# A change to a kernel

A Trainium2 kernel in Tile. Each change is traced through the code before it is run; then its result is given, and at the end why.

## The inputs

From the reference program:

~~~python
D_MODEL = 1024
BATCH = 1
SEQ = 512
DEPTH = 2
N_A = DEPTH // 2
N_B = DEPTH - N_A
N_HEADS = 16
HEAD_DIM = D_MODEL // N_HEADS
CONV_W = 31
FFN_DIM = 2816
FFN_CONV_W = 3
PLE_DIM = 256
Q_BLOCK = 128
LN_EPS = 1e-5
DN_ALPHA = (2.0 * DEPTH) ** 0.25
DN_BETA = (8.0 * DEPTH) ** -0.25
DEPTH_2 = 1
HEAD_DIM_2 = 64
ROPE_DIM = HEAD_DIM_2 // 4
ROPE_THETA = 500000.0
DIFF_HEADS = 4
DIFF_V_DIM = 2 * HEAD_DIM_2
NSA_HEADS = 8
NSA_KV_HEADS = 2
NSA_GROUP = NSA_HEADS // NSA_KV_HEADS
N_BRANCH = 3
CMP_BLOCK = 32
CMP_STRIDE = 16
CMP_HIDDEN = 4 * HEAD_DIM_2
SEL_BLOCK = 64
SEL_TOP_N = 16
WINDOW = 512
D_FF = 2816
SEL_Q_CHUNK = 64
MIX_WIDTH = DIFF_HEADS * DIFF_V_DIM + NSA_HEADS * HEAD_DIM_2
IN_SIZES = (DIFF_HEADS * 2 * HEAD_DIM_2, DIFF_HEADS * 2 * HEAD_DIM_2, DIFF_HEADS * DIFF_V_DIM,
            NSA_HEADS * HEAD_DIM_2) + (NSA_KV_HEADS * HEAD_DIM_2,) * 6 + (NSA_HEADS * N_BRANCH,)
IN_WIDTH = sum(IN_SIZES)
EPS = 1e-6
NEG_INF = -1e30
FORCE_SCORE = 1e9
def setup_inputs(seed=0):
    out = dict(first_inputs(seed))
    for name, value in second_inputs(seed + 1).items():
        if name != "x":
            out[name + "_2"] = value
    return out
def setup_inputs(seed=0):
    import zlib
    import numpy as np
    out = dict(_drawn_inputs(seed))
    spreads = {}
    factors = {'a_pw1_b': 4.302,
     'a_ln_g': 4.801,
     'a_ln_b': 4.452,
     'ffn_conv_b': 6.452,
     'lambda_k2_2': 40.875,
     'cmp_pe_k_2': 25.554,
     'a_pw2_b': 3.458}
    for name, (base, spread) in spreads.items():
        noise = np.random.default_rng([zlib.crc32(name.encode()), seed]).standard_normal(out[name].shape)
        drawn = base * np.exp(spread * noise) if base else spread * noise
        out[name] = jnp.asarray(drawn.astype(out[name].dtype))
    for name, factor in factors.items():
        out[name] = (out[name] * factor).astype(out[name].dtype)
    return out
~~~

## The kernel

This version passes the check below. Parts that the changes do not touch are left out, as marked.

~~~python
import math
from contextlib import ExitStack, contextmanager
import numpy as np
import concourse.bass as bass
import concourse.tile as tile
from concourse import mybir
from concourse.masks import make_identity
from concourse._compat import with_exitstack
F32 = mybir.dt.float32
F32R = mybir.dt.float32r
BF16 = mybir.dt.bfloat16
AF = mybir.ActivationFunctionType
OP = mybir.AluOpType
AX = mybir.AxisListType
P = 128
S = 512
D = 1024
F = 2816
ND = D // P
WCOLS = 4 * 264
# ... lines 21 to 26 stand in the diff
LN_EPS = 1e-5
EPS = 1e-6
A = (0, 256)
B = (256, 512)
FULL = (0, 512)
VEC = {}
def _vec_cols():
    at = 0
    for name, n in (
        ("pw1_b", 16), ("dw_w", ND * CONV_W), ("dw_b", ND), ("aln_g", ND), ("aln_b", ND),
        ("pw2_b", ND), ("mix_g0", ND), ("mix_g1", ND), ("mix_b0", ND), ("mix_b1", ND),
        ("fcw0", 3 * NF), ("fcw1", 3 * NF), ("fcb0", NF), ("fcb1", NF),
        ("ffn_g0", ND), ("ffn_g1", ND), ("ffn_b0", ND), ("ffn_b1", ND),
        ("f1pre", ND), ("f1post", ND), ("mpre", ND), ("mpost", ND), ("f2pre", ND), ("f2post", ND),
        ("subln", 1),
    ):
        VEC[name] = at
        at += n
    return at
NVEC = _vec_cols()
@with_exitstack
def body(ctx: ExitStack, tc: tile.TileContext, ins, outs, stop=99):
    nc = tc.nc
    PSUM = bass.MemoryType.PSUM
    cst = ctx.enter_context(tc.tile_pool(name="cst", bufs=1))
    wst = ctx.enter_context(tc.tile_pool(name="wst", bufs=3))
    wsp = ctx.enter_context(tc.tile_pool(name="wsp", bufs=NW))
    resp = ctx.enter_context(tc.tile_pool(name="res", bufs=1))
    tmp = ctx.enter_context(tc.tile_pool(name="tmp", bufs=2))
    class Pools:
        mm = z = zt = aux = more = nrm = None
        extra = turn = 0
    @contextmanager
    def banks(mm, aux, z=0, zt=0):
        with ExitStack() as es:
            for t, n in (("aux", aux), ("zt", zt), ("mm", mm), ("z", z)):
                if n:
                    setattr(Pools, t, es.enter_context(tc.tile_pool(name=f"ps_{t}", bufs=n, space=PSUM, reuse_waits="tile")))
            yield
    def bank(kind, name):
        return getattr(Pools, kind).tile([P, S], F32, name=name, tag=kind)
    @contextmanager
    def more_weights(n):
        with tc.tile_pool(name="wx", bufs=n, reuse_waits="tile") as Pools.more:
            Pools.extra, Pools.turn = n, 0
# ... lines 72 to 74 left out
    def dense():
        with banks(mm=6, aux=2), tc.tile_pool(name="nrm", bufs=2, reuse_waits="tile") as Pools.nrm:
            yield
    def sbuf(name):
        return tc.tile_pool(name=name, bufs=1, reuse_waits="tile")
    def mmps(name):
        return bank("mm", name)
    def zps(name):
        return bank("z", name)
    def auxps(name):
        return bank("aux", name)
    def wload(src, nk=8, eng=None, place=None):
# ... lines 87 to 89 left out
        if place:
            h, l = place
        else:
            pool = wsp if Pools.turn % (NW + Pools.extra) < NW else Pools.more
            Pools.turn += 1
            h = pool.tile([P, WCOLS], F32R, name="wh", tag="wh")
            l = pool.tile([P, WCOLS], F32R, name="wl", tag="wl")
        nc.scalar.activation(h[:, :n], w[:, :n], AF.Copy)
        (eng or nc.vector).tensor_sub(l[:, :n], w[:, :n], h[:, :n])
        return tuple(t[:, :n].rearrange("p (k b) -> p k b", k=nk) for t in (h, l))
    def gemm(acc, w, xs, c=FULL, k0=0, start=True, stop=True):
        h, l = w
        s = slice(*c)
# ... lines 103 to 107 left out
    def split(dst, src, c=FULL, eng=None):
        s = slice(*c)
        nc.scalar.activation(dst[0][:, s], src[:, s], AF.Copy)
        (eng or nc.vector).tensor_sub(dst[1][:, s], src[:, s], dst[0][:, s])
# ... lines 112 to 116 left out
    ident = cst.tile([P, P], F32, name="ident")
    make_identity(nc, ident)
# ... lines 119 to 130 left out
    def rstd_cols(var, out):
        nc.gpsimd.tensor_tensor(out, var, neghalf[:, :2], op=OP.pow)
    class LayerNorm:
        def __init__(self, ys, c):
            self.ys, self.c, self.s = ys, c, slice(*c)
# ... lines 136 to 145 left out
        def shift(self, y):
            if self.n == 0:
                yr = Pools.nrm.tile([P, 256], F32R, name="yr", tag="yr", bufs=1)
                nc.scalar.activation(yr, y, AF.Copy)
                cp = auxps("cshift")
                nc.tensor.matmul(cp[:, :256], ones_r, yr, start=True, stop=True)
                self.cs = Pools.nrm.tile([P, 256], F32, name="cs", tag="cs")
                nc.scalar.activation(self.cs, cp[:, :256], AF.Copy)
        def more(self, m, y):
            if self.n == 0:
                self.first = m
                nc.scalar.activation(self.s2, y, AF.Square)
            else:
                if self.n == 1:
                    nc.gpsimd.tensor_add(self.s1, self.ys[self.first][:, self.s], y)
# ... lines 161 to 166 left out
        def finish(self):
            tp = auxps("stat")
            for i in range(4):
                s = (self.s1, self.s2)[i // 2][:, i % 2 * P:(i % 2 + 1) * P]
                nc.tensor.matmul(tp[:, i:i + 1], s, inv[:, 1:2], start=i == 0, stop=i == 3, skip_group_check=True)
            mq = tmp.tile([P, 4], F32, name="mq", tag="mq")
            nc.vector.tensor_copy(mq, tp[:, :4])
            var = tmp.tile([P, 2], F32, name="var", tag="var")
            nc.vector.tensor_mul(var, mq[:, 0:2], mq[:, 0:2])
            nc.vector.scalar_tensor_tensor(var, mq[:, 2:4], LN_EPS, var, op0=OP.add, op1=OP.subtract)
            nc.vector.tensor_scalar_max(var, var, LN_EPS)
            rs = tmp.tile([P, 2], F32, name="rs", tag="rs")
            rstd_cols(var, rs)
            bp = auxps("bcast")
            for i in range(2):
                nc.tensor.transpose(bp[:, i * P:(i + 1) * P], mq[:, i:i + 1].to_broadcast([P, P]), ident)
            for i in range(2):
                nc.tensor.transpose(bp[:, (2 + i) * P:(3 + i) * P], rs[:, i:i + 1].to_broadcast([P, P]), ident)
            self.bc = tmp.tile([P, 2, 256], F32, name="bc", tag="bc")
            nc.scalar.activation(self.bc, bp.rearrange("p (a b) -> p a b", a=2), AF.Copy)
# ... lines 187 to 207 left out
    def rms_rows(s2, nb, i, bc):
        tp = auxps("stat")
        for j in range(nb):
            nc.tensor.matmul(tp[:, j:j + 1], s2[:, j * P:(j + 1) * P], inv[:, i:i + 1], start=j == 0, stop=j == nb - 1,
                             skip_group_check=True)
        st = tmp.tile([P, 4], F32, name="st", tag="st")
# ... lines 214 to 221 left out
    def rms_to_res(rn, g, after):
        bc = tmp.tile([P, 256], F32, name="rb", tag="bc")
# ... lines 224 to 229 left out
    class Rows:
        bc, by = None, None
# ... lines 232 to 236 left out
    def new_rows(c):
        if c is A:
            Rows.bc = resp.tile([P, S], F32, name="rows", tag="rows")
            Rows.by = {}
    def res_then_x(rn, g_post, g_pre):
        new_rows(rn.c)
        nx = RMSNorm(res, rn.c, nc.gpsimd)
# ... lines 244 to 248 left out
    def ln_then_x(ln, g, b, g_pre):
        new_rows(ln.c)
        ln.finish()
        nx = RMSNorm(res, ln.c, nc.gpsimd)
# ... lines 253 to 258 left out
    def tail(src, xs, evac, norm, after, nk=8, lag=8):
        na, nb = norm(A), norm(B)
        ws = {}
        for m in range(ND - lag):
            ps = mmps("pt")
# ... lines 264 to 267 left out
        for n, c in ((na, A), (nb, B)):
            for m in range(ND - lag, ND):
                if c is A:
                    ws[m] = wload(src(m), nk)
                ps = mmps("pt")
# ... lines 273 to 285 left out
    def conformer():
# ... lines 287 to 290 left out
        with more_weights(1), sbuf("conv") as cp:
            hp = [cp.tile([P, 30 + S], F32, name=f"hp{m}", tag=f"hp{m}") for m in range(ND)]
            ys = [cp.tile([P, S], F32, name=f"y{m}", tag=f"y{m}") for m in range(ND)]
            for m in range(ND):
                nc.gpsimd.memset(hp[m][:, :30], 0.0)
                pa, pg = mmps("pa"), mmps("pg")
# ... lines 297 to 302 left out
            def conv_pe(m, c, st=None):
                st = {} if st is None else st
                a0, a1 = c
                if st:
                    hh, hl, ds = st["h"]
                else:
                    hh, hl, ds = st["h"] = conv_pe_parts(m)
# ... lines 310 to 318 left out
            def conv_pe_parts(m):
                hh = cp.tile([P, 30 + S], F32R, name="hh", tag="hh", bufs=2)
                hl = cp.tile([P, 30 + S], F32R, name="hl", tag="hl", bufs=2)
# ... lines 322 to 378 left out
    def conformer_out():
        def evac(m, ps, c):
# ... lines 381 to 384 left out
    def ffn(i, after):
        with ExitStack() as es:
# ... lines 387 to 418 left out
                             fp.tile([P, S], F32R, name="hl", tag="hl", bufs=10))
# ... lines 420 to 427 left out
            for m in range(ND):
                pg, pp = mmps("pg"), mmps("pp")
# ... lines 430 to 435 left out
            def evac(m, ps, c):
# ... lines 437 to 439 left out
            for k0, k1 in ((0, 6), (6, 14)):
# ... lines 441 to 443 left out
                for m in range(ND):
                    po = mmps("po")
# ... lines 446 to 452 left out
    def sticks():
        with more_weights(2), sbuf("att") as ap:
# ... lines 455 to 463 left out
            os_ = res
# ... lines 465 to 469 left out
            def project(m, cs=(FULL,), st=None):
                st = {} if st is None else st
                for c in cs:
# ... lines 473 to 475 left out
                        qk[m] = [(ap.tile([P, S], F32R, name="ah", tag=f"{t}h", bufs=3),
                                  ap.tile([P, S], F32R, name="al", tag=f"{t}l", bufs=3)) for t in "qk"]
                    for i in range(2):
                        ps = mmps("pqk")
                        gemm(ps, st["w"][i], xs, c)
                        h, l = qk[m][i]
                        sc = 0.125 if i == 0 else 1.0
# ... lines 483 to 488 left out
            def values(m, jjs=(0, 1), st=None):
# ... lines 490 to 493 left out
                for jj in jjs:
                    pv = mmps("pv")
                    for j2 in range(2):
                        j = 2 * jj + j2
                        js = slice(j * P, (j + 1) * P)
# ... lines 499 to 506 left out
                    dst = vv[m][:, 2 * jj:2 * jj + 2]
# ... lines 508 to 512 left out
            def att_tile(n):
                return ap.tile([P, S], F32R, name=n, tag=n, bufs=8)
            UNITS = (((2, 0, 256),), ((1, 0, 128), (3, 384, 384)), ((0, 0, 0),))
            WIDTH = (256, 512, 512)
            def head(m, b):
                rows = slice(64 * b, 64 * b + 64)
                (qh, ql), (kh, kl) = ((h[rows], l[rows]) for h, l in qk[m])
                zs, Ls = [], {}
                for u, n in zip(UNITS, WIDTH):
                    z = zps("z")
                    for j, at, q0 in u:
                        js = slice(j * P, (j + 1) * P)
                        o = z[:, at:at + S - q0]
                        nc.tensor.matmul(o, kh[:, js], qh[:, q0:], start=at == 0, stop=False, skip_group_check=True)
                        nc.tensor.matmul(o, kh[:, js], ql[:, q0:], start=False, stop=False, skip_group_check=True)
                        nc.tensor.matmul(o, kl[:, js], qh[:, q0:], start=False, stop=True, skip_group_check=True)
                    zs.append(z)
                    e = tmp.tile([P, S], F32, name="e", tag="sg")
                    nc.scalar.activation(e[:, :n], z[:, :n], AF.Abs)
                    nc.scalar.activation(e[:, :n], e[:, :n], AF.Exp, scale=-1.0)
                    nc.scalar.activation(e[:, :n], e[:, :n], AF.Ln, bias=1.0)
                    nc.vector.scalar_tensor_tensor(e[:, :n], z[:, :n], 0.0, e[:, :n], op0=OP.max, op1=OP.add)
                    for j, at, q0 in u:
                        keep_later(e[:, at:at + P])
# ... lines 537 to 539 left out
                    for j, at, q0 in u:
                        Ls[j] = (lh, ll, at, q0)
                pav = auxps("pav")
                nmm = 0
                for u, n, z in zip(UNITS, WIDTH, zs):
                    for j, at, q0 in u:
                        for j2 in range(3, j - 1, -1):
                            lh, ll, at2, q2 = Ls[j2]
                            w = tri if j2 == j else ones
                            o = z[:, at + q2 - q0:at + S - q0]
                            for l in (lh, ll):
                                nc.tensor.matmul(o, w, l[:, at2:at2 + S - q2], start=False, stop=True, skip_group_check=True)
                    a = tmp.tile([P, S], F32, name="a", tag="ct")
                    nc.scalar.activation(a[:, :n], z[:, :n], AF.Exp)
                    for j, at, q0 in u:
                        keep_later(a[:, at:at + P])
                    ah, al = att_tile("ath"), att_tile("atl")
                    nc.vector.tensor_copy(ah[:, :n], a[:, :n])
                    nc.vector.tensor_sub(al[:, :n], a[:, :n], ah[:, :n])
                    for j, at, q0 in u:
                        w = vv[m][:, j, m % 2, 128 * b:128 * b + 128]
                        for t in (ah, al):
                            nc.tensor.matmul(pav[:, q0:], w, t[:, at:at + S - q0], start=nmm == 0, stop=nmm == 7,
                                             skip_group_check=True)
                            nmm += 1
                other = tmp.tile([P, S], F32, name="other", tag="bc")
                orow = slice(64 - 64 * b, 128 - 64 * b)
                nc.scalar.activation(other[rows], pav[orow], AF.Copy)
                nc.vector.tensor_add(os_[m][rows], pav[rows], other[rows])
            st = [project(0, (A,)), project(1, (A,)), values(0, (0,))]
            project(0, (B,), st[0])
            project(1, (B,), st[1])
            values(0, (1,), st[2])
            for m in range(ND):
                with tc.high_priority(offset=PRIO):
                    for b in range(2):
                        head(m, b)
# ... lines 577 to 580 left out
            for m in range(ND):
                x = tmp.tile([P, S], F32, name="x", tag="ct")
                nc.vector.tensor_add(x, xs[m][0], xs[m][1])
                split(xs[m], os_[m])
                nc.scalar.activation(res[m], x, AF.Copy, scale=ALPHA)
    def sticks_out(after):
        def evac(m, ps, c):
            c = slice(*c)
            nc.vector.tensor_add(res[m][:, c], res[m][:, c], ps[:, c])
        tail(lambda m: ins["wo"][m], xs, evac, lambda c: LayerNorm(res, c), after)
    def swiglu(n, after):
        with ExitStack() as es:
# ... lines 593 to 595 left out
            def up(f, c=FULL, st=None):
                st = {} if st is None else st
                s = slice(*c)
                if not st:
                    st["w"] = wload(ins[f"{n}_gate"][f]), wload(ins[f"{n}_up"][f])
                    hs[f] = (fp.tile([P, S], F32R, name="hh", tag="hh", bufs=9),
                             fp.tile([P, S], F32R, name="hl", tag="hl", bufs=9))
                pg, pu = mmps("pg"), mmps("pu")
                gemm(pg, st["w"][0], xs, c)
                gemm(pu, st["w"][1], xs, c)
                ct = tmp.tile([P, S], F32, name="ct", tag="ct")[:, :c[1] - c[0]]
                nc.vector.tensor_mul(ct, pg[:, s], Rows.bc[:, s])
                nc.scalar.activation(ct, ct, AF.Silu)
                nc.gpsimd.tensor_mul(ct, ct, Rows.bc[:, s])
                nc.vector.tensor_mul(ct, ct, pu[:, s])
                nc.scalar.activation(hs[f][0][:, s], ct, AF.Copy)
                nc.vector.tensor_sub(hs[f][1][:, s], ct, hs[f][0][:, s])
                return st
            st = [up(f, A) for f in range(HEAD)]
            for f in range(HEAD):
                up(f, B, st[f])
            f = HEAD
            for k0, k1 in ((0, 6), (6, 14)):
# ... lines 619 to 621 left out
                for m in range(ND):
                    po = mmps("po")
                    gemm(po, wload(ins[f"{n}_down"][m][:, k0:k1], k1 - k0), [hs[k] for k in range(k0, k1)])
                    if k0 == 0:
                        nc.scalar.activation(acc[m], po, AF.Copy)
                    else:
                        nc.vector.tensor_add(acc[m], acc[m], po)
# ... lines 629 to 631 left out
            def evac(m, ps, c):
                c = slice(*c)
                nc.vector.tensor_add(acc[m][:, c], acc[m][:, c], ps[:, c])
            tail(lambda m: ins[f"{n}_down"][m][:, 14:22], [hs[k] for k in range(14, 22)], evac,
                 lambda c: RMSNorm(acc, c), after)
    def mixer():
        with sbuf("mix") as mp:
            os_ = [mp.tile([P, S], F32, name=f"o{m}", tag=f"o{m}") for m in range(ND)]
            rope = mp.tile([P, 2, S], F32, name="rope")
            nc.sync.dma_start(rope, ins["rope"])
            for s in (slice(*A), slice(*B)):
                nc.vector.tensor_mul(rope[:, :, s], rope[:, :, s], Rows.bc[:, s].unsqueeze(1).to_broadcast([P, 2, 256]))
            swapf = tmp.tile([P, P], F32, name="swapf", tag="ct")
            nc.sync.dma_start(swapf, ins["swap"])
            swap = mp.tile([P, P], F32R, name="swap")
            nc.scalar.activation(swap, swapf, AF.Copy)
            cmaskf = tmp.tile([P, 2, 4, 32], F32, name="cmaskf", tag="sg")
            nc.sync.dma_start(cmaskf, ins["cmask"])
            cmask = mp.tile([P, 2, 4, 32], BF16, name="cmask")
            nc.vector.tensor_copy(cmask, cmaskf)
            identb = mp.tile([P, P], BF16, name="identb")
            nc.vector.tensor_copy(identb, ident)
            negf = tmp.tile([P, P], F32, name="negf", tag="bc")
            nc.gpsimd.memset(negf, 0.0)
            nc.gpsimd.affine_select(out=negf, in_=negf, pattern=[[-1, P]], compare_op=OP.is_ge, fill=-1e30,
                                    base=0, channel_multiplier=1)
            negb = mp.tile([P, P], BF16, name="negb")
            nc.vector.tensor_copy(negb, negf)
            lam4 = mp.tile([64, 4], F32, name="lam4")
            nc.sync.dma_start(lam4, ins["lam"])
            lamp = mp.tile([64, 2], F32, name="lamp")
            nc.vector.tensor_mul(lamp, lam4[:, 0:2], lam4[:, 2:4])
            ones64 = tmp.tile([64, P], F32, name="ones64", tag="bc")
            nc.gpsimd.memset(ones64, 1.0)
            pl = auxps("pl")
            nc.tensor.matmul(pl[:, :2], ones64, lamp, start=True, stop=True)
            lame = mp.tile([P, 2], F32, name="lame")
            nc.scalar.activation(lame, pl[:, :2], AF.Exp)
            nlam = mp.tile([P, 1], F32, name="nlam")
            nc.vector.tensor_sub(nlam, lame[:, 1:2], lame[:, 0:1])
# ... lines 672 to 689 stand in the diff
                u = tmp.tile([P, S], F32, name="u", tag="sg")[:, :n]
# ... lines 691 to 711 stand in the diff
                        wh, wl = (w[:, k % 4, :] for w in ws[k // 4])
                        xh, xl = xs[k]
                        nc.tensor.matmul(o, xh[:, t], wh, start=k == 0, stop=False)
# ... lines 715 to 783 stand in the diff
                vh, vl = st["v"]
# ... lines 785 to 801 stand in the diff
                hs = slice(h % 2 * P, (h % 2 + 1) * P)
                for j, q0, ah, al in turned(p0):
                    for w, a in ((vhl["v"][0], ah), (vhl["v"][0], al), (vhl["v"][1], ah)):
                        nc.tensor.matmul(pav[:, q0:], w[:, j, hs], a, start=n == 0, stop=n == 11,
                                         skip_group_check=True)
                        n += 1
                o = os_[h]
                nc.scalar.activation(o, pav, AF.Copy)
                sq = tmp.tile([P, S], F32, name="osq", tag="ct")
                nc.scalar.activation(sq, o, AF.Square)
                bc = tmp.tile([P, S], F32, name="obc", tag="bc")
                rms_rows(sq, 4, 0, bc)
# ... lines 814 to 826 stand in the diff
                nc.gpsimd.memset(xp[:, :, 256:264], 0.0)
                xr = tmp.tile([P, S], F32, name="xr", tag="ct")
                nc.vector.tensor_mul(xr, ps, Rows.bc)
                for g in range(2):
                    src = xr[64 * g:64 * g + 64].rearrange("p (n two) -> p two n", two=2)
                    for par in range(2):
                        nc.scalar.activation(xp[64 * par:64 * par + 64, g, :256], src[:, par], AF.Copy)
# ... lines 834 to 840 stand in the diff
                    nc.scalar.activation(hl[:, :, 0], st, AF.Copy)
                    nc.vector.tensor_sub(hl[:, :, 1], st, hl[:, :, 0])
                    wh, wl = wload(ins["cw1"][i, k0 // 4], 4)
                    for k in range(4):
                        lhs = hl[:, k].rearrange("p a b -> p (a b)")
                        nc.tensor.matmul(ph[:, :256], lhs, wh[:, k], start=k0 + k == 0, stop=False)
                        nc.tensor.matmul(ph[:, :256], lhs, wl[:, k], start=False, stop=k0 + k == 15)
                hid = tmp.tile([P, 256], F32, name="hid", tag="ct")
# ... lines 849 to 855 stand in the diff
                for f in range(2):
                    if i == 0:
                        nc.tensor.matmul(po[:, :64], w2[:, f], ge[:, f], start=f == 0, stop=f == 1)
                    else:
                        nc.tensor.matmul(po[:64, :64], ge[:, f], w2[:, f, :64], start=f == 0, stop=f == 1)
                if i == 0:
                    kf = tmp.tile([P, 64], F32, name="kf", tag="ge", bufs=1)
                    nc.gpsimd.memset(kf, 0.0)
                    for g in range(2):
                        nc.scalar.activation(kf[64 * g:64 * g + 64, 32 * g:32 * g + 32],
                                             po[64 * g:64 * g + 64, 32 * g:32 * g + 32], AF.Copy)
                    nc.scalar.activation(kcd[0], kf, AF.Copy)
                    nc.vector.tensor_sub(kcd[1], kf, kcd[0])
                else:
# ... lines 870 to 877 stand in the diff
                    for b, t in enumerate((vs, vw)):
                        for g, h0 in ((0, 0), (1, 64)):
                            src = pv[:, b * P + g * 64:b * P + g * 64 + 64]
                            hi, lo = t[:, j, g, h0:h0 + 64], t[:, j, g, 64 - h0:128 - h0]
# ... lines 882 to 888 stand in the diff
                for i in range(4):
                    qsl = slice(i * P, (i + 1) * P)
                    o = zc[:, i * 64:i * 64 + 64]
                    nc.tensor.matmul(o, q[0][:, qsl], kcd[0], start=i == 0, stop=False, skip_group_check=True)
                    nc.tensor.matmul(o, q[0][:, qsl], kcd[1], start=False, stop=False, skip_group_check=True)
                    nc.tensor.matmul(o, q[1][:, qsl], kcd[0], start=False, stop=True, skip_group_check=True)
                sc = tmp.tile([P, 4, 2, 32], F32, name="sc", tag="sg")
                flat = sc.rearrange("p i g c -> p (i g) c")
                nc.vector.tensor_add(sc, zc[:, :256].rearrange("p (i g c) -> p i g c", i=4, g=2),
                                     cmask[:, 0].unsqueeze(2).to_broadcast([P, 4, 2, 32]))
# ... lines 899 to 905 stand in the diff
                nc.vector.tensor_scalar_max(sm, sm, 0.5)
                nc.vector.reciprocal(sm, sm)
# ... lines 908 to 964 stand in the diff
            v1 = diff_v(1)
            t3 = diff_qk(3)
            first(diff, 2, t2, v1)
# ... lines 968 to 984 stand in the diff
                return
            for m in range(ND):
                split(xs[m], os_[m])
    def mixer_out(after):
        with sbuf("mixo") as mp:
            acc = [mp.tile([P, S], F32, name=f"acc{m}", tag=f"acc{m}") for m in range(ND)]
            def evac(m, ps, c):
                c = slice(*c)
                nc.scalar.activation(acc[m][:, c], ps[:, c], AF.Copy)
            tail(lambda m: ins["wout"][m], xs, evac, lambda c: RMSNorm(acc, c), after)
    def store(rn):
        rms_to_res(rn, "f2post", lambda m: nc.sync.dma_start(outs["out"][m][:, rn.s], res[m][:, rn.s]))
    with dense():
        conformer()
        with more_weights(4):
            conformer_out()
            if stop <= 1:
                return dump()
# ... lines 1003 to 1005 left out
    with banks(mm=2, aux=2, z=4):
# ... lines 1007 to 1017 left out
    with banks(mm=2, aux=1, z=3, zt=2):
# ... lines 1019 to 1037 left out
def layout(a):
# ... lines 1039 to 1045 left out
    for _, src, how in VECS:
# ... lines 1047 to 1054 left out
    o["vec"] = np.ascontiguousarray(np.concatenate(cols, axis=1))
# ... lines 1056 to 1065 left out
    for n, src in (("f1", "ff1"), ("f2", "ff2")):
        for t in ("gate", "up", "down"):
            o[f"{n}_{t}"] = blocks(a[f"{src}_w_{t}_2"][0])
    w = a["w_in_2"][0]
    dq, dk, dv, nq, kc, vc, ks, vs, kw, vw, gl = np.split(
        w, np.cumsum([512, 512, 512, 512, 128, 128, 128, 128, 128, 128]), axis=1)
    nq = nq.reshape(D, 2, 4, 64).transpose(0, 2, 1, 3).reshape(D, 512)
    o["win"] = blocks(np.concatenate([dq, dk, nq, kc, vc, ks, kw], axis=1))
    gl = gl.reshape(D, 8, 3)
    tok = [np.concatenate([x, gl[:, :, i]], axis=1)
           for i, x in enumerate((dv[:, :256], dv[:, 256:], np.concatenate([vs, vw], axis=1)))]
    o["wtok"] = np.ascontiguousarray(np.stack(tok).reshape(3, 2, 4, P, 264).transpose(0, 1, 3, 2, 4))
    wo = a["w_out_2"][0]
    o["wout"] = blocks(np.concatenate(
        [wo[:512], wo[512:].reshape(2, 4, 64, D).transpose(1, 0, 2, 3).reshape(512, D)], axis=0))
    o["lam"] = np.ascontiguousarray(np.concatenate(
        [a[f"lambda_{n}_2"] for n in ("q1", "q2", "k1", "k2")], axis=0).T)
    o["pe"] = np.ascontiguousarray(np.stack(
        [a[f"cmp_pe_{n}_2"][0].reshape(16, P).T for n in "kv"], axis=1))
# ... lines 1085 to 1103 left out
    o["cmask"] = np.ascontiguousarray(np.stack(
        [np.where(valid, 0.0, -1e30), np.where(valid, 1.0, 0.0)], axis=1).astype(np.float32))
    return o
def kernel(**inputs):
# ... lines 1108 to 1111 left out
    ins = {
        k: nc.dram_tensor(f"in_{k}_dram", x.shape, mybir.dt.from_np(x.dtype), kind="ExternalInput").ap()
        for k, x in arrays.items()
    }
    outs = {"out": nc.dram_tensor("out_0_dram", (ND, P, S), F32, kind="ExternalOutput").ap()}
# ... lines 1117 to 1121 left out
~~~

## The check

Each version is built for the chip and then run in the instruction-level simulator with its race detector on. The run must end, and the outputs must be finite and agree with the reference within bounds. A version can fail by a data race, a semaphore race, a deadlock, NaN or inf, wrong values, a read of memory that it has not written, or a refusal by the build. The simulator fills memory that was never written with NaN and refuses most reads of bytes that still belong to an earlier tile. Tile gives a tile its slot at its first write; tiles of one tag take their slots in the order in which the code first writes them, while other ready work may be reordered; a deadlock over slots is found when the kernel is built. The race detector takes semaphore waits and drains, with what follows from them, as order. Queue order serves between TensorE's matmuls and transposes, except in the row-tile case below; on another engine it does not order a compute instruction's write after an earlier compute instruction's read, whatever the distance. It also counts as data races, when nothing orders them, two engines on one PSUM bank and 32-partition quadrant, reads included; two matmuls from different row tiles of one tiling mode into one bank and quadrant; and two Pool instructions in which different Q7 cores both read or both write the same 16 partitions, the cores being counted from each operand's start partition. A wait on an engine's compute instruction covers its earlier compute instructions. Most reads of SBUF or PSUM bytes last written under another tensor's name are refused, padding included.

## Change 1, to the kernel above

~~~diff
--- before.py
+++ after.py
@@ -21,6 +21,8 @@
 NW = 4
 HEAD = 4
 PRIO = 600
+SCALE = 0.125
+ON_POOL = (0, 1, 2)
 NF = F // P
 CONV_W = 31
 ALPHA = 4.0 ** 0.25
@@ -672,18 +674,17 @@
             nc.vector.tensor_scalar_sub(nlam, nlam, 0.2)
             sub8 = mp.tile([P, 1], F32, name="sub8")
             nc.vector.tensor_scalar_mul(sub8, v("subln"), 0.8)
-            glraw = mp.tile([P, 4, 3, 8], F32, name="glraw")
             gates = mp.tile([P, 4, 3, 8], F32, name="gates")
             def pair(h, l, bufs):
                 return (mp.tile([P, S], F32R, name=h, tag=h, bufs=bufs),
                         mp.tile([P, S], F32R, name=l, tag=l, bufs=bufs))
-            def rotate(ps, dst, c):
+            def rotate(ps, dst, c, sc, kind):
                 s = slice(*c)
                 n = c[1] - c[0]
-                rh, rl = (t[:, :n] for t in pair("ah", "al", 4))
+                rh, rl = (t[:, s] for t in dst)
                 nc.scalar.activation(rh, ps[:, s], AF.Copy)
                 nc.vector.tensor_sub(rl, ps[:, s], rh)
-                pp = zps("pp")
+                pp = bank(kind, "pp")
                 nc.tensor.matmul(pp[:, :n], swap, rh, start=True, stop=False)
                 nc.tensor.matmul(pp[:, :n], swap, rl, start=False, stop=True)
                 t = tmp.tile([P, S], F32, name="t", tag="ct")[:, :n]
@@ -691,21 +692,24 @@
                 nc.vector.tensor_mul(t, ps[:, s], rope[:, 0, s])
                 nc.vector.tensor_mul(u, pp[:, :n], rope[:, 1, s])
                 nc.gpsimd.tensor_add(t, t, u)
-                nc.scalar.activation(dst[0][:, s], t, AF.Copy)
-                nc.vector.tensor_sub(dst[1][:, s], t, dst[0][:, s])
-            def feat(i, dst, c=FULL, st=None):
+                nc.scalar.activation(dst[0][:, s], t, AF.Copy, scale=sc)
+                if sc == 1.0:
+                    nc.vector.tensor_sub(dst[1][:, s], t, dst[0][:, s])
+                else:
+                    nc.vector.scalar_tensor_tensor(dst[1][:, s], t, sc, dst[0][:, s], op0=OP.mult, op1=OP.subtract)
+            def feat(i, dst, c=FULL, st=None, sc=1.0, kind="mm"):
                 st = {} if st is None else st
                 if not st:
                     st["w"] = wload(ins["win"][i])
-                ps = mmps("pf")
+                ps = bank(kind, "pf")
                 gemm(ps, st["w"], xs, c)
                 if dst is not None:
-                    rotate(ps, dst, c)
+                    rotate(ps, dst, c, sc, kind)
                 return ps
-            def rows(i, evac, js=range(4), ws=None, spare=None):
+            def rows(i, evac, js=range(4), ws=None, spare=None, kind="mm"):
                 ws = ws or [wload(ins["wtok"][i, h], 4, place=spare and spare[h]) for h in range(2)]
                 for j in js:
-                    pv = mmps("pv")
+                    pv = bank(kind, "pv")
                     t = slice(j * P, (j + 1) * P)
                     o = pv[:, :264]
                     for k in range(ND):
@@ -715,69 +719,86 @@
                         nc.tensor.matmul(o, xh[:, t], wl, start=False, stop=False)
                         nc.tensor.matmul(o, xl[:, t], wh, start=False, stop=k == ND - 1)
                     r = Rows.by[A if j < 2 else B][:, j % 2:j % 2 + 1]
-                    nc.scalar.activation(glraw[:, j, i], pv[:, 256:264], AF.Copy, scale=r)
+                    nc.scalar.activation(gates[:, j, i], pv[:, 256:264], AF.Copy, scale=r)
                     evac(j, pv, r)
                 return ws
-            QUNITS = (((3, 0, 0),), ((2, 0, 1), (0, 384, 2)), ((1, 0, 3),))
-            UNITS = (((0, 0, 0),), ((1, 0, 128), (3, 384, 384)), ((2, 0, 256),))
-            KWIDTH = (512, 512, 256)
+            QUNITS = (((3, 0),), ((2, 0),), ((1, 0), (0, 256)))
+            QWIDTH = (512, 384, 384)
+            UNITS = (((0, 0, 0),), ((1, 0, 128),), ((3, 0, 256), (2, 256, 256)))
+            KWIDTH = (512, 384, 512)
+            last_keys = [pair(f"zh{i}", f"zl{i}", 1) for i in range(2)]
+            for p in last_keys:
+                for t in p:
+                    nc.gpsimd.memset(t[:, :P].bitcast(F32), 0.0)
+            turn = [0]
             def softmax(q, k, rw):
                 (qh, ql), (kh, kl) = ((h[rw], l[rw]) for h, l in (q, k))
                 mx = tmp.tile([P, 4], F32, name="mx", tag="mx", bufs=4)
                 sm = tmp.tile([P, 4], F32, name="sm", tag="sm", bufs=4)
                 full, b0 = mp.tile([P, 2 * S + 256], F32, name="p", tag="p", bufs=3), 0
                 ps_ = []
-                for u in QUNITS:
+                for u, n in zip(QUNITS, QWIDTH):
                     z = zps("z")
-                    for i, at, _ in u:
-                        w = (i + 1) * P
-                        qs = slice(i * P, w)
+                    for i, at in u:
+                        w = max((i + 1) * P, 256)
+                        qs = slice(i * P, (i + 1) * P)
                         o = z[:, at:at + w]
                         nc.tensor.matmul(o, qh[:, qs], kh[:, :w], start=at == 0, stop=False, skip_group_check=True)
                         nc.tensor.matmul(o, qh[:, qs], kl[:, :w], start=False, stop=False, skip_group_check=True)
                         nc.tensor.matmul(o, ql[:, qs], kh[:, :w], start=False, stop=False, skip_group_check=True)
-                        nc.tensor.matmul(z[:, at + w - P:at + w], identb, negb, start=False, stop=True,
+                        nc.tensor.matmul(z[:, at + i * P:at + (i + 1) * P], identb, negb, start=False, stop=True,
                                          skip_group_check=True)
-                    for i, at, c in u:
-                        nc.vector.tensor_reduce(mx[:, c:c + 1], z[:, at:at + (i + 1) * P], axis=AX.X, op=OP.max)
-                    c0, c1 = u[0][2], u[-1][2] + 1
-                    nc.vector.tensor_scalar_mul(mx[:, c0:c1], mx[:, c0:c1], -0.125)
-                    p = full[:, b0:min(b0 + S, 2 * S + 256)]
-                    b0 += S
-                    for i, at, c in u:
-                        w = (i + 1) * P
-                        nc.scalar.activation(p[:, at:at + w], z[:, at:at + w], AF.Exp, bias=mx[:, c:c + 1],
-                                             scale=0.125, accum_out=sm[:, c:c + 1])
+                    p = full[:, b0:b0 + n]
+                    b0 += n
+                    for i, at in u:
+                        nc.vector.tensor_reduce(mx[:, i:i + 1], z[:, at:at + (i + 1) * P], axis=AX.X, op=OP.max, negate=True)
+                    for i, at in u:
+                        w = slice(at, at + (i + 1) * P)
+                        nc.scalar.activation(p[:, w], z[:, w], AF.Exp, bias=mx[:, i:i + 1], accum_out=sm[:, i:i + 1])
                     ps_.append(p)
                 rc = tmp.tile([P, 4], F32, name="rc", tag="rc", bufs=4)
                 nc.vector.reciprocal(rc, sm)
                 return ps_, rc
-            def turned(ps_, kind="zt"):
-                place = {i: (p, at) for u, p in zip(QUNITS, ps_) for i, at, _ in u}
+            def scaled(p, r):
+                for u, pp in zip(QUNITS, p):
+                    for i, at in u:
+                        w = pp[:, at:at + (i + 1) * P]
+                        if i in ON_POOL:
+                            nc.gpsimd.tensor_mul(w, w, r[:, i:i + 1].to_broadcast([P, (i + 1) * P]))
+                        else:
+                            nc.vector.tensor_scalar_mul(w, w, r[:, i:i + 1])
+            def turned(ps_):
+                place = {i: (p, at) for u, p in zip(QUNITS, ps_) for i, at in u}
                 for u, n in zip(UNITS, KWIDTH):
-                    zt = bank(kind, "zt")
+                    zt = bank("zt", "zt")
                     for j, at, q0 in u:
                         for i in range(j, 4):
                             p, pa = place[i]
-                            nc.tensor.transpose(zt[:, at + (i - j) * P:at + (i - j + 1) * P],
-                                                p[:, pa + j * P:pa + (j + 1) * P], ident)
-                    ah, al = pair("ah", "al", 4)
-                    nc.scalar.activation(ah[:, :n], zt[:, :n], AF.Copy)
-                    nc.vector.tensor_sub(al[:, :n], zt[:, :n], ah[:, :n])
+                            to = at + i * P - q0
+                            nc.tensor.transpose(zt[:, to:to + P], p[:, pa + j * P:pa + (j + 1) * P], ident)
+                    if len(u) > 1:
+                        ah, al = last_keys[turn[0] % 2]
+                        turn[0] += 1
+                        w = slice(P, n)
+                    else:
+                        ah, al = pair("ah", "al", 3)
+                        w = slice(0, n)
+                    nc.scalar.activation(ah[:, w], zt[:, w], AF.Copy)
+                    nc.vector.tensor_sub(al[:, w], zt[:, w], ah[:, w])
                     for j, at, q0 in u:
                         yield j, q0, ah[:, at:at + S - q0], al[:, at:at + S - q0]
-            def diff_qk(h, c=FULL, st=None):
+            def diff_qk(h, c=FULL, st=None, kind="mm"):
                 st = {} if st is None else st
                 for i, t in enumerate("qk"):
                     if t not in st:
                         st[t] = pair(f"{t}h", f"{t}l", 2)
                         st[i] = {}
-                    feat(4 * i + h, st[t], c, st[i])
+                    feat(4 * i + h, st[t], c, st[i], SCALE if t == "q" else 1.0, kind)
                 return st
             def vpair():
                 return tuple(mp.tile([P, WCOLS], F32R, name=n, tag=n, bufs=2)[:, :4 * 256].rearrange("p (j d) -> p j d", j=4)
                              for n in ("vh", "vl"))
-            def diff_v(i, js=range(4), st=None, spare=None):
+            def diff_v(i, js=range(4), st=None, spare=None, kind="mm"):
                 st = {} if st is None else st
                 if not st:
                     st["v"] = vpair()
@@ -785,17 +806,17 @@
                 def evac(j, pv, r):
                     nc.scalar.activation(vh[:, j], pv[:, :256], AF.Copy, scale=r)
                     nc.vector.scalar_tensor_tensor(vl[:, j], pv[:, :256], r, vh[:, j], op0=OP.mult, op1=OP.subtract)
-                st["w"] = rows(i, evac, js, st.get("w"), spare)
+                st["w"] = rows(i, evac, js, st.get("w"), spare, kind)
                 return st
             def diff(h, t, vhl):
                 p0, r0 = softmax(t["q"], t["k"], slice(0, 64))
                 p1, r1 = softmax(t["q"], t["k"], slice(64, 128))
                 nc.vector.tensor_scalar_mul(r1, r1, nlam)
+                scaled(p1, r1)
                 for u, a, b in zip(QUNITS, p0, p1):
-                    for i, at, c in u:
+                    for i, at in u:
                         s = slice(at, at + (i + 1) * P)
-                        nc.vector.tensor_scalar_mul(b[:, s], b[:, s], r1[:, c:c + 1])
-                        nc.vector.scalar_tensor_tensor(a[:, s], a[:, s], r0[:, c:c + 1], b[:, s],
+                        nc.vector.scalar_tensor_tensor(a[:, s], a[:, s], r0[:, i:i + 1], b[:, s],
                                                        op0=OP.mult, op1=OP.add)
                 pav = auxps("pav")
                 n = 0
@@ -814,13 +835,12 @@
                 nc.vector.tensor_mul(o, o, bc)
                 nc.vector.tensor_scalar_mul(o, o, sub8)
             kcd = [mp.tile([P, 64], F32R, name=f"kcd{i}", tag=f"kcd{i}") for i in range(2)]
-            vcd = mp.tile([64, P], F32R, name="vcd")
+            vcd = mp.tile([P, 2, P], F32R, name="vcd")
+            nc.gpsimd.memset(vcd.bitcast(F32), 0.0)
             pe = mp.tile([P, 2, 16], F32, name="pe")
             nc.sync.dma_start(pe, ins["pe"])
-            fold = mp.tile([P, 64], F32, name="fold")
-            nc.vector.tensor_add(fold, ident[:, 0:64], ident[:, 64:128])
             def compress(i):
-                w2 = tmp.tile([P, 2, P], F32, name="w2", tag="w2", bufs=1)
+                w2 = tmp.tile([P, 2, P], F32, name="w2", tag="bc")
                 nc.sync.dma_start(w2, ins["cw2"][i])
                 ps = feat(12 + i, None)
                 xp = wst.tile([P, WCOLS], F32, name="xp", tag="w")[:, :528].rearrange("p (g n) -> p g n", g=2)
@@ -834,7 +854,7 @@
                 ph = zps("ph")
                 for k0 in range(0, 16, 4):
                     st = tmp.tile([P, 4, 64], F32, name="st", tag="sg")
-                    hl = mp.tile([P, 4, 2, 64], F32R, name="sthl", tag="ah", bufs=4)
+                    hl = mp.tile([P, 4, 2, 64], F32R, name="sthl", tag="ah", bufs=3)
                     for k in range(4):
                         nc.vector.tensor_scalar(st[:, k].rearrange("p (g c) -> p g c", g=2),
                                                 xp[:, :, k0 + k:k0 + k + 249:8], pe[:, i, k0 + k:k0 + k + 1], None, op0=OP.add)
@@ -849,7 +869,9 @@
                 nc.scalar.activation(hid, ph[:, :256], AF.Copy)
                 pf = auxps("pf")
                 for f in range(2):
-                    nc.tensor.matmul(pf[:, f * 64:f * 64 + 64], hid[:, f * P:(f + 1) * P], fold, start=True, stop=True)
+                    for h in range(2):
+                        nc.tensor.matmul(pf[:, f * 64:f * 64 + 64], hid[:, f * P:(f + 1) * P],
+                                         ident[:, h * 64:h * 64 + 64], start=h == 0, stop=h == 1)
                 ge = tmp.tile([P, 2, 64], F32, name="ge", tag="ge", bufs=1)
                 nc.scalar.activation(ge, pf[:, :P].rearrange("p (f c) -> p f c", f=2), AF.Gelu_apprx_tanh)
                 po = auxps("po")
@@ -870,8 +892,9 @@
                     for g in range(2):
                         rw = slice(32 * g, 32 * g + 32)
                         h0 = 64 * g
-                        nc.scalar.activation(vcd[rw, h0:h0 + 64], po[rw, :64], AF.Copy)
-                        nc.vector.tensor_sub(vcd[rw, 64 - h0:128 - h0], po[rw, :64], vcd[rw, h0:h0 + 64])
+                        nc.scalar.activation(vcd[rw, g, h0:h0 + 64], po[rw, :64], AF.Copy)
+                        nc.vector.tensor_sub(vcd[rw, g, 64 - h0:128 - h0], po[rw, :64], vcd[rw, g, h0:h0 + 64])
+                    nc.scalar.activation(vcd[64:], vcd[:64], AF.Copy)
             def nsa_v():
                 vs, vw = (t.rearrange("p j (g d) -> p j g d", g=2) for t in vpair())
                 def evac(j, pv, r):
@@ -882,7 +905,7 @@
                             nc.scalar.activation(hi, src, AF.Copy, scale=r)
                             nc.vector.scalar_tensor_tensor(lo, src, r, hi, op0=OP.mult, op1=OP.subtract)
                 rows(2, evac)
-                nc.scalar.activation(gates, glraw, AF.Sigmoid)
+                nc.scalar.activation(gates, gates, AF.Sigmoid)
                 return vs, vw
             def compressed(q, t):
                 zc = zps("zc")
@@ -899,7 +922,7 @@
                 mx = tmp.tile([P, 8], F32, name="cmx", tag="cmx")
                 nc.vector.tensor_reduce(mx, flat, axis=AX.X, op=OP.max)
                 nc.vector.tensor_sub(flat, flat, mx.unsqueeze(2).to_broadcast([P, 8, 32]))
-                nc.scalar.activation(flat, flat, AF.Exp, scale=0.125)
+                nc.scalar.activation(flat, flat, AF.Exp)
                 nc.vector.tensor_mul(sc, sc, cmask[:, 1].unsqueeze(2).to_broadcast([P, 4, 2, 32]))
                 sm = tmp.tile([P, 8], F32, name="csm", tag="csm")
                 nc.vector.tensor_reduce(sm, flat, axis=AX.X, op=OP.add)
@@ -908,57 +931,48 @@
                 nc.vector.tensor_mul(sm.rearrange("p (i g) -> p i g", g=2), sm.rearrange("p (i g) -> p i g", g=2),
                                      gates[:, :, 0, t:t + 5:4])
                 nc.vector.tensor_mul(flat, flat, sm.unsqueeze(2).to_broadcast([P, 8, 32]))
-                zt = zps("zt")
+                zt = bank("zt", "zt")
                 for i in range(4):
                     nc.tensor.transpose(zt[:64, i * P:(i + 1) * P], sc[:, i].rearrange("p a b -> p (a b)"), ident)
-                pc = (mp.tile([64, S], F32R, name="pch", tag="pch"), mp.tile([64, S], F32R, name="pcl", tag="pcl"))
-                nc.scalar.activation(pc[0], zt[:64], AF.Copy)
-                nc.vector.tensor_sub(pc[1], zt[:64], pc[0])
+                pc = mp.tile([P, S], F32R, name="pc", tag="pc", bufs=2)
+                nc.scalar.activation(pc[:64], zt[:64], AF.Copy)
+                nc.vector.tensor_sub(pc[64:], zt[:64], pc[:64])
                 return pc
-            def nsa(t, q, ks, kw, vs, vw):
-                pc = compressed(q, t)
-                for g in range(2):
-                    rw = slice(64 * g, 64 * g + 64)
-                    cr = slice(g * 32, g * 32 + 32)
-                    pav = auxps("pav")
-                    n = 0
-                    for a in pc:
-                        nc.tensor.matmul(pav, vcd[cr], a[cr], start=n == 0, stop=False, skip_group_check=True)
-                        n += 1
-                    for br, k, vt in ((1, ks, vs), (2, kw, vw)):
-                        p, r = softmax(q, k, rw)
-                        head = t + 4 * g
-                        for u, pp in zip(QUNITS, p):
-                            for i, at, c in u:
-                                nc.vector.tensor_mul(r[:, c:c + 1], r[:, c:c + 1], gates[:, i, br, head:head + 1])
-                                w = slice(at, at + (i + 1) * P)
-                                nc.vector.tensor_scalar_mul(pp[:, w], pp[:, w], r[:, c:c + 1])
-                        for j, q0, ah, al in turned(p):
-                            for a in (ah, al):
-                                nc.tensor.matmul(pav[:, q0:], vt[:, j, g], a, start=False, stop=n == 17,
-                                                 skip_group_check=True)
-                                n += 1
-                    other = tmp.tile([P, S], F32, name="other", tag="bc")
-                    orow = slice(64 - 64 * g, 128 - 64 * g)
-                    nc.scalar.activation(other[rw], pav[orow], AF.Copy)
-                    nc.vector.tensor_add(os_[4 + t][rw], pav[rw], other[rw])
+            def nsa(t, g, q, pc, ks, kw, vs, vw):
+                rw = slice(64 * g, 64 * g + 64)
+                pav = auxps("pav")
+                nc.tensor.matmul(pav, vcd[:, g], pc, start=True, stop=False, skip_group_check=True)
+                n = 0
+                for br, k, vt in ((1, ks, vs), (2, kw, vw)):
+                    p, r = softmax(q, k, rw)
+                    nc.vector.tensor_mul(r, r, gates[:, :, br, t + 4 * g])
+                    scaled(p, r)
+                    for j, q0, ah, al in turned(p):
+                        for a in (ah, al):
+                            nc.tensor.matmul(pav[:, q0:], vt[:, j, g], a, start=False, stop=n == 15,
+                                             skip_group_check=True)
+                            n += 1
+                other = tmp.tile([P, S], F32, name="other", tag="bc")
+                orow = slice(64 - 64 * g, 128 - 64 * g)
+                nc.scalar.activation(other[rw], pav[orow], AF.Copy)
+                nc.vector.tensor_add(os_[4 + t][rw], pav[rw], other[rw])
             def first(f, *a):
                 with tc.high_priority(offset=PRIO):
-                    f(*a)
+                    return f(*a)
             def key(i):
                 k = pair("kh", "kl", 2)
                 feat(i, k)
                 return k
             def query(t):
                 q = pair("qh", "ql", 2)
-                feat(8 + t, q)
+                feat(8 + t, q, sc=SCALE)
                 return q
             spare = (tuple(mp.tile([P, WCOLS], F32R, name=n, tag=n, bufs=2) for n in ("vh", "vl")),
                      tuple(mp.tile([P, 2 * S + 256], F32R, name="p", tag="p", bufs=3) for _ in range(2)))
-            t0, v0, t1 = diff_qk(0, A), diff_v(0, (0, 1), spare=spare), diff_qk(1, A)
-            diff_qk(0, B, t0)
-            diff_v(0, (2, 3), v0)
-            diff_qk(1, B, t1)
+            t0, v0, t1 = diff_qk(0, A, kind="zt"), diff_v(0, (0, 1), spare=spare, kind="z"), diff_qk(1, A, kind="zt")
+            diff_qk(0, B, t0, kind="zt")
+            diff_v(0, (2, 3), v0, kind="z")
+            diff_qk(1, B, t1, kind="zt")
             first(diff, 0, t0, v0)
             t2 = diff_qk(2)
             first(diff, 1, t1, v0)
@@ -968,17 +982,19 @@
             vs, vw = nsa_v()
             compress(0)
             ks = key(14)
-            q0 = query(0)
+            q = {0: query(0)}
             first(diff, 3, t3, v1)
             compress(1)
             kw = key(15)
-            q1 = query(1)
-            first(nsa, 0, q0, ks, kw, vs, vw)
-            q2 = query(2)
-            first(nsa, 1, q1, ks, kw, vs, vw)
-            q3 = query(3)
-            first(nsa, 2, q2, ks, kw, vs, vw)
-            first(nsa, 3, q3, ks, kw, vs, vw)
+            pc = first(compressed, q[0], 0)
+            q[1] = query(1)
+            for t in range(4):
+                first(nsa, t, 0, q[t], pc, ks, kw, vs, vw)
+                nx = first(compressed, q[t + 1], t + 1) if t < 3 else None
+                first(nsa, t, 1, q[t], pc, ks, kw, vs, vw)
+                pc = nx
+                if t < 2:
+                    q[t + 2] = query(t + 2)
             if stop == 5.5:
                 for m in range(ND):
                     nc.scalar.activation(res[m], os_[m], AF.Copy)
~~~

### Trace

1. Inventory by hunk.
 - Constants: `SCALE`, `ON_POOL`.
 - `rotate`/`feat`/`rows`: `glraw` goes; the rounded copy goes into `dst` instead of the `ah`/`al` pair; PSUM comes from `bank(kind, ...)`; a scale is applied.
 - `softmax`/`turned`: new `QUNITS`, `QWIDTH`, `UNITS`, `KWIDTH`; `negate=True`; persistent `last_keys` (`zh0`, `zl0`, `zh1`, `zl1`); `ah`/`al` bufs 4 to 3.
 - `scaled`: multiplies in place on Pool or VectorE.
 - `diff_qk`/`diff_v`: gain `kind`. `diff` calls `scaled`.
 - `compress`: `vcd` becomes [128,2,128], `fold` goes, `w2` moves to tag `bc`.
 - `compressed`/`nsa`: `pc` is one [128,512] tile with bufs 2; `zt` moves to the zt pool; `nsa` takes one group per call.
 - Tail: new call order with two live `pc`.

2. `rotate`. `rh, rl = (t[:, s] for t in dst)` is written, read by the two `swap` matmuls, then `dst[0][:, s]` is rewritten from `t`. Could the rewrite overtake the matmul reads? `t` includes `u`, which reads `pp`, the matmul result, so the data chain itself puts the rewrite later. `dst[1]` follows `dst[0]` and the same `t`. With sc=0.125, dst0 is the rounded 0.125t and dst1 = 0.125t − dst0. Correct.

3. Banks for `kind`. The last `banks` line gives mm=2, aux=1, z=3, zt=2, eight in all. With kind "zt" or "mm", first writes run pf0, pp0, pf1, pp1. pf1 needs pf0's slot, freed by `tensor_mul(t, ps...)` and the copies, which need nothing later in code. pp1 needs pp0's slot, freed by the `u` multiply. `pv` on z has three slots and one live tile per j. No cycle. Which `banks` block holds `mixer()` is left out, but the zt use already in `turned` needs the one with zt.

4. `softmax`, by units.
 - Unit 0: i=3, at 0, w=512. Unit 1: i=2, w=384. Unit 2: i=1, at 0, w=256, then i=0, at 256, w=max(128,256)=256, ending at column 512, exactly one bank.
 - i=0 has start False. The `start=at == 0` of i=1 cleared the bits of the whole 2 KiB bank over all written quadrants, as the Trainium skill's PSUM page states, so columns 256..511 are overwritten, then accumulated.
 - The mask goes to `at + i*P`: 384, 256, 128 and 256. All are the diagonal blocks.
 - i=0 also multiplies keys 128..255, future keys, but max and exp read only 128 columns. Those keys exist: `diff_qk(.., A, ..)` precedes `diff`, and `key` is FULL.
 - `p`: offsets 0, 512, 896; 512+384+384 = 1280, the tile's width.

5. Scale consistency. q carries 0.125; the old `-0.125` and `scale=0.125` are gone from `softmax`, and `compressed` drops its `scale=0.125`, its q coming from `query` with `sc=SCALE`. `negate=True` gives −max as bias. The mask value −1e30 still gives exp 0. Every column of `mx` and `sm` is written for i = 3, 2, 1, 0 before the reciprocal, and the columns are now in i order, matching `gates[:, :, br, head]`, shape [128,4].

6. `turned`.
 - Unit 0, j=0: `to` = 0, 128, 256, 384. Unit 1, j=1, q0=128: i=1..3 gives 0, 128, 256; n=384.
 - Unit 2: j=3, at 0, q0 256: i=3 gives 128. j=2, at 256: i=2 gives 256, i=3 gives 384. Columns 128..511 are written and `w = slice(P, n)` copies just those.
 - The yield for j=3 is `ah[:, 0:256]`, added at `pav[:, 256:]`. Columns 0..127 stand for query block 2 against key block 3, which must be zero. Who writes them? The memset `t[:, :P].bitcast(F32)` on all four tiles, never rewritten. No unwritten PSUM is read.
 - Reuse of a `last_keys` pair two turns later rewrites 128..511 after earlier matmul reads; same tile, so Tile orders it.
 - Counts: `diff` 4×3=12, stop at 11; `nsa` 2×4×2=16, stop at 15, started by the `vcd` matmul over all 512 columns.

7. Is a zero written through an F32 bitcast acceptable to an F32R matmul? The value is exactly representable. The Trainium skill does not state a rule on how float32r operands must be produced, so a builder refusal cannot be established. The same question arises for `vcd.bitcast(F32)`. It stays a small risk.

8. `scaled`. `nc.gpsimd.tensor_mul(w, w, r...to_broadcast)` is SBUF only, legal for Pool. All operands start at partition 0, so each Q7 core keeps its 16 partitions. VectorE handles i=3, a disjoint column range, and `scalar_tensor_tensor` or `transpose` then reads through Tile's dependencies. `nlam` is multiplied into `r1` before `scaled(p1, r1)`.

9. `gates`. `rows` writes `gates[:, j, i]` for i=0,1 (`diff_v`) and 2 (`nsa_v`), all j, before the in-place Sigmoid in `nsa_v`. First gate reads are in `compressed` and `nsa`, later. Complete.

10. `compress`. pf accumulates `hid` times `ident[:, 0:64]` then `[:, 64:128]`, the sum `fold` gave. f=1's start clears bits, but f=0 is finished and data stays. `w2` in `bc` (2 slots) is held over `feat(12 + i, None)`, which uses no `bc`; its last use needs nothing that waits on `bc`. No deadlock.

11. `vcd` and `pc`. Rows 32g..32g+31 of `vcd[:, g]` receive hi and lo values, all else is zero, and `vcd[64:]` copies rows 0..63. `pc[:64]` is hi, `pc[64:]` is lo, so one matmul with K=128 equals the two former ones. `tensor_sub(pc[64:], zt[:64], pc[:64])` has one PSUM and one SBUF input, both at partition 0; output in another quadrant only makes VectorE hold. Legal.

12. Slots in the tail. q bufs 2: q[2] is made after `nsa(0, 1)`, the last reader of q[0]; q[3] after q[1]'s. `compressed(q[t+1])` finds q[1], q[2], q[3] already made. `pc` bufs 2: pc(t) and pc(t+1) are live; pc(t+2) comes after `nsa(t, 1)` ended. zt in `compressed` frees at its two copies. aux=1: `pav` of group 0 is freed before group 1's. `ah` with 3: each is freed by its matmuls, earlier in code.

13. SBUF bytes per partition. Change: +8192 (`zh`/`zl`) −4096 (`ah`/`al`) +512 (`vcd`) −1024 (`w2`) −384 (`glraw`) −256 (`fold`) +0 (`pc`) = +2944. An estimate of the whole:
 - wst 12672, wsp 33792.
 - res, xs and rows about 51200.
 - Mixer tiles about 97440: os 16384, rope 4096, q/k 16384, vh/vl 16896, p 15360, ah/al 12288, last_keys 8192, pc 4096, and the small ones.
 - tmp about 13450.
 - cst about 3950, vec alone 2340.

 The sum is near 212500 against about 208 KiB. The `xs` and constant tiles are on left-out lines, so the total is uncertain by several hundred bytes. It fits by this estimate, narrowly.

14. Weighing. Indices, counts, zero fill, scaling and slot lifetimes all close. The riskiest new access is the matmul reading `ah[:, 0:128]` for j=3, closed by the `last_keys` memset. What remains open is a build refusal: space first, then the bitcast zeros. Neither is shown to occur, so a pass is expected.

Verdict before the run: it passes the check (chance of passing: 77 in 100).

### Result

The version passed the check.

## Why change 1 passed

A near version failed with a data race:

~~~text
PsumBankConflict: PSUM bank conflict (core 0): PE WRITE(pav_17900) and the earlier PE WRITE(pav_17900) both use PSUM bank 0, partitions 0-31, and nothing orders them: the earlier instruction is PE instruction #10677 and engine PE is only synchronized with PE instructions through #10671. PSUM collision: two Tensor Engine matmuls from different row tiles (stationary operands at SBUF partitions 0 and 64, tiling mode 32x128) write the same PSUM bank quadrant (partitions 0-127 and 0-127) without ordering. The PE array runs different row tiles of one tiling mode concurrently; on trn2 this is NRT error 1004 (PSUM_COLLISION) at 4 or more fp32 columns per matmul and silently wrong sums at 1-2 columns [cut]
~~~

From that version to this one (the hunks that bear on the fault; one other is left out):

~~~diff
--- before.py
+++ after.py
@@ -836,9 +836,10 @@
                 nc.vector.tensor_scalar_mul(o, o, sub8)
             kcd = [mp.tile([P, 64], F32R, name=f"kcd{i}", tag=f"kcd{i}") for i in range(2)]
-            vcd = mp.tile([P, P], F32R, name="vcd")
+            vcd = mp.tile([P, 2, P], F32R, name="vcd")
+            nc.gpsimd.memset(vcd.bitcast(F32), 0.0)
             pe = mp.tile([P, 2, 16], F32, name="pe")
             nc.sync.dma_start(pe, ins["pe"])
             def compress(i):
-                w2 = tmp.tile([P, 2, P], F32, name="w2", tag="w2", bufs=1)
+                w2 = tmp.tile([P, 2, P], F32, name="w2", tag="bc")
                 nc.sync.dma_start(w2, ins["cw2"][i])
                 ps = feat(12 + i, None)
@@ -892,6 +893,6 @@
                         rw = slice(32 * g, 32 * g + 32)
                         h0 = 64 * g
-                        nc.scalar.activation(vcd[rw, h0:h0 + 64], po[rw, :64], AF.Copy)
-                        nc.vector.tensor_sub(vcd[rw, 64 - h0:128 - h0], po[rw, :64], vcd[rw, h0:h0 + 64])
+                        nc.scalar.activation(vcd[rw, g, h0:h0 + 64], po[rw, :64], AF.Copy)
+                        nc.vector.tensor_sub(vcd[rw, g, 64 - h0:128 - h0], po[rw, :64], vcd[rw, g, h0:h0 + 64])
                     nc.scalar.activation(vcd[64:], vcd[:64], AF.Copy)
             def nsa_v():
@@ -941,9 +942,6 @@
                 rw = slice(64 * g, 64 * g + 64)
                 pav = auxps("pav")
+                nc.tensor.matmul(pav, vcd[:, g], pc, start=True, stop=False, skip_group_check=True)
                 n = 0
-                for h in range(2):
-                    cr = slice(64 * h + 32 * g, 64 * h + 32 * g + 32)
-                    nc.tensor.matmul(pav, vcd[cr], pc[cr], start=n == 0, stop=False, skip_group_check=True)
-                    n += 1
                 for br, k, vt in ((1, ks, vs), (2, kw, vw)):
                     p, r = softmax(q, k, rw)
~~~

The place most easily broken is the compressed term that opens `pav`. Its contraction joins rounded weights in `pc[:64]` with residuals in `pc[64:]`, which start on different row tiles.

The near version issued one matmul per half, with `cr = slice(64 * h + 32 * g, 64 * h + 32 * g + 32)`. For g = 0 the stationary operands start at partitions 0 and 64, and both write all of `pav`. The message names that pair and the rule: different row tiles of one mode (32x128) on one bank and quadrant, unordered. The Trainium skill's PSUM page agrees and reports error 1004 or silently wrong sums on trn2, so the near version would be harmful on a chip.

This version issues one full-height matmul, `nc.tensor.matmul(pav, vcd[:, g], pc, start=True, ...)`, leaving no second row tile. Taking all 128 rows brings in the other group's, so `vcd` gains a group axis and `nc.gpsimd.memset(vcd.bitcast(F32), 0.0)` makes those rows contribute zero. `nc.scalar.activation(vcd[64:], vcd[:64], AF.Copy)` repeats the values for the residual half.

Before the change, `vcd[cr]` with `cr = slice(g * 32, g * 32 + 32)` used the same row tile for both halves of `pc`, so queue order sufficed.

The trace in hindsight. The forecast was right. Step 11 decided it: one matmul over K=128, with zeros in the other group's rows, gives the former sum. It closed the values and the VectorE operands but never asked about row tiles, the hazard that this form removes. Step 14 therefore named the j=3 zeros in `last_keys` as the riskiest access. 

Recounted: mask columns 384, 256, 128, 256; 12 and 16 value matmuls; `p` width 1280; net growth 2944 bytes; 585 vector columns, 2340 bytes.

The result settles the doubts of steps 7 and 13 for this build: the bitcast zeros were accepted and the space sufficed. Step 13's total and step 3's choice of bank block rested partly on left-out lines.

To carry over. When a change stacks two halves of an operand on different partitions, check whether matmuls on each half start at different row tiles and write the same PSUM bank. If they are merged into one taller matmul, check that the extra rows are written and contribute zero.
